# A change to a kernel

A Trainium2 kernel in Tile. Each change is traced through the code before it is run; then its result is given, and at the end why.

## The inputs

From the reference program:

~~~python
D_MODEL = 1024
BATCH = 1
SEQ = 1024
DEPTH = 1
DEC_BATCH = 1
DEC_SEQ = 64
PAST_LEN = 1024
CHUNK = 64
N_PREV_CHUNKS = 8
BAND_PAST = N_PREV_CHUNKS * CHUNK
BAND = BAND_PAST + CHUNK
HEAD_DIM = 64
H_A = 8
H_B = 8
WIDTH_A = H_A * HEAD_DIM
WIDTH_B = H_B * HEAD_DIM
MIX_WIDTH = WIDTH_A + WIDTH_B
IN_COLS = 3 * WIDTH_A + 3 * WIDTH_B + H_B
REL_CLIP = 128
Q_BLOCK = 128
N_MEM = 256
H_M = 4
HEAD_DIM_M = D_MODEL // H_M
D_FF = 2816
CONV_W = 3
EPS = 1e-6
kernel_name = "hybrid_chunk_band_fox_stream_step"
_drawn_inputs = setup_inputs
def setup_inputs(seed: int = 0) -> dict:
    key = jax.random.key(seed)
    ks = jax.random.split(key, 32)
    f32 = jnp.float32
    L = DEPTH
    la = min(BAND_PAST, PAST_LEN)
    def nrm(k, shape, scale=1.0):
        return jax.random.normal(k, shape, f32) * scale
    def gain(k, shape):
        return 1.0 + 0.1 * nrm(k, shape)
    return {
        'x_prompt': nrm(ks[0], (BATCH, SEQ, D_MODEL)),
        'x_sample': nrm(ks[1], (DEC_BATCH, DEC_SEQ, D_MODEL)),
        'cache_a_k': nrm(ks[2], (L, DEC_BATCH, la, H_A, HEAD_DIM)),
        'cache_a_v': nrm(ks[3], (L, DEC_BATCH, la, H_A, HEAD_DIM)),
        'cache_b_k': nrm(ks[4], (L, DEC_BATCH, PAST_LEN, H_B, HEAD_DIM)),
        'cache_b_v': nrm(ks[5], (L, DEC_BATCH, PAST_LEN, H_B, HEAD_DIM)),
        'cache_b_logf': jax.nn.log_sigmoid(3.0 + nrm(ks[6], (L, DEC_BATCH, PAST_LEN, H_B))),
        'cache_mem_k': nrm(ks[7], (L, DEC_BATCH, N_MEM, H_M, HEAD_DIM_M)),
        'cache_mem_v': nrm(ks[8], (L, DEC_BATCH, N_MEM, H_M, HEAD_DIM_M)),
        'state_conv': nrm(ks[9], (L, DEC_BATCH, CONV_W - 1, D_FF)),
        'mem_prompt': nrm(ks[10], (BATCH, N_MEM, D_MODEL)),
        'w_in': nrm(ks[11], (L, D_MODEL, IN_COLS), D_MODEL ** -0.5),
        'b_f': 3.0 + 0.1 * nrm(ks[12], (L, H_B)),
        'g_qa': gain(ks[13], (L, HEAD_DIM)),
        'g_ka': gain(ks[14], (L, HEAD_DIM)),
        'rel_bias': nrm(ks[15], (L, H_A, 2 * REL_CLIP + 1), 0.1),
        'g_qb': gain(ks[16], (L, HEAD_DIM)),
        'g_kb': gain(ks[17], (L, HEAD_DIM)),
        'w_o': nrm(ks[18], (L, MIX_WIDTH, D_MODEL), MIX_WIDTH ** -0.5),
        'g_norm1': gain(ks[19], (L, D_MODEL)),
        'g_norm2': gain(ks[20], (L, D_MODEL)),
        'g_mem': gain(ks[21], (L, D_MODEL)),
        'w_mq': nrm(ks[22], (L, D_MODEL, D_MODEL), D_MODEL ** -0.5),
        'w_mkv': nrm(ks[23], (L, D_MODEL, 2 * D_MODEL), D_MODEL ** -0.5),
        'g_mq': gain(ks[24], (L, HEAD_DIM_M)),
        'g_mk': gain(ks[25], (L, HEAD_DIM_M)),
        'w_mo': nrm(ks[26], (L, D_MODEL, D_MODEL), D_MODEL ** -0.5),
        'g_norm3': gain(ks[27], (L, D_MODEL)),
        'w_up': nrm(ks[28], (L, D_MODEL, 2 * D_FF), D_MODEL ** -0.5),
        'w_conv': nrm(ks[29], (L, CONV_W, D_FF), CONV_W ** -0.5),
        'b_conv': nrm(ks[30], (L, D_FF), 0.02),
        'w_down': nrm(ks[31], (L, D_FF, D_MODEL), D_FF ** -0.5),
    }
def setup_inputs(seed=0):
    import zlib
    import numpy as np
    out = dict(_drawn_inputs(seed))
    spreads = {}
    factors = {'cache_b_logf': 2.864,
     'g_qa': 7.228,
     'rel_bias': 8.0,
     'g_norm2': 4.99,
     'g_mq': 4.36,
     'b_conv': 5.477}
    for name, (base, spread) in spreads.items():
        noise = np.random.default_rng([zlib.crc32(name.encode()), seed]).standard_normal(out[name].shape)
        drawn = base * np.exp(spread * noise) if base else spread * noise
        out[name] = __import__('jax').numpy.asarray(drawn.astype(out[name].dtype))
    for name, factor in factors.items():
        out[name] = (out[name] * factor).astype(out[name].dtype)
    return out
~~~

## The kernel

This version passes the check below. Parts that the changes do not touch are left out, as marked.

~~~python
from contextlib import ExitStack
import concourse.bass as bass
import concourse.tile as tile
from concourse import mybir
from concourse._compat import with_exitstack
F32 = mybir.dt.float32
F32R = mybir.dt.float32r
ACT = mybir.ActivationFunctionType
ALU = mybir.AluOpType
AX = mybir.AxisListType
PSUM = bass.MemoryType.PSUM
DRAM = bass.MemoryType.DRAM
P = 128
T = 1024
S = 64
N = T + S
D = 1024
KT = 8
NT = T // P
NF = 22
PAIRS = (0, 1, 2, 3, 4, 5, 6, 7)
SAMPLES = (4, 7, 5, 6, 0, 1, 3, 2)
SLOW = 7
LEFT = (0, 0, 0, 15)
PER = (4, 8, 9, 12, 6, 5, 6, 0, 0)
STAGE, MIXES = 4, 8
EPS = 1e-6
NEG = -1e30
# ... lines 29 to 34 stand in the diff
    act, dve, pool, pe = nc.scalar, nc.vector, nc.gpsimd, nc.tensor
    def f32(ap):
        return ap.bitcast(F32)
    act.preload_act_table_set("natural_log_exp_and_others")
    const = ctx.enter_context(tc.tile_pool(name="const", bufs=1, side="left"))
    dram = ctx.enter_context(tc.tile_pool(name="dram", bufs=1, space=DRAM))
    ident = const.tile([P, P], F32, name="ident")
    pool.memset(ident, 0.0)
    pool.affine_select(out=ident, in_=ident, compare_op=ALU.not_equal, fill=1.0, base=0,
                       pattern=[[-1, P]], channel_multiplier=1)
    gcol = const.tile([P, 4, KT], F32, name="gcol")
# ... lines 46 to 51 left out
    mixd = dram.tile([8, P, T], F32, name="mixd")
    sqk = dram.tile([8, S, 512], F32, name="sqk")
    sv = dram.tile([8, S, P], F32, name="sv")
    rows = dram.tile([8, P, 769], F32, name="rows")
    negc = dram.tile([8, T], F32, name="negc")
    negs = dram.tile([8, N], F32, name="negs")
    def rsq(pl, ms, out, n, rows=P):
        y = pl.tile([rows, n], F32, name="rsq_y", bufs=3)
        a = pl.tile([rows, n], F32, name="rsq_a", bufs=3)
        act.activation(y, ms, ACT.Ln)
        act.activation(y, y, ACT.Exp, scale=-0.5)
        dve.tensor_tensor(a, ms, y, op=ALU.mult)
        dve.scalar_tensor_tensor(a, a, -0.5, y, op0=ALU.mult, op1=ALU.mult)
        dve.scalar_tensor_tensor(out, a, 1.5, y, op0=ALU.add, op1=ALU.mult)
    small = ctx.enter_context(tc.tile_pool(name="small", bufs=1, side="left"))
    rstd1 = small.tile([P, 9], F32, name="rstd1")
    eps1 = small.tile([P, 9], F32, name="eps1")
    ssq = small.tile([P, 9], F32, name="ssq")
    flog = small.tile([P, 9, 8], F32, name="flog")
    ctok = small.tile([P, NT, 8], F32, name="ctok")
    stok = small.tile([P, 4], F32, name="stok")
    msum, rmem, emem = (small.tile([P, 2], F32, name=x) for x in ("msum", "rmem", "emem"))
# ... lines 74 to 80 stand in the diff
    def bank(tag):
        return ps.tile([P, 512], F32, name=tag, bufs=1 if tag in ("tq", "O") else 2)
    left = ExitStack()
    xp = left.enter_context(tc.tile_pool(name="xp", bufs=1, side="left"))
    wp = left.enter_context(tc.tile_pool(name="wp", bufs=1, side="left"))
    x2 = [xp.tile([P, KT, T], F32R, name=f"x{n}") for n in ("hi", "lo")]
    xs = xp.tile([P, KT, 2, S], F32R, name="xs")
    def load_w(p, k):
        nw = 392 if p == 0 else 384
        raw = wp.tile([P, 392], F32, name="wraw", bufs=4)
        nc.sync.dma_start(raw[:, :nw], i["w0"][k] if p == 0 else i["w1"][p - 1, k])
        return raw
    def split_w(p, k, raw):
        nw = 392 if p == 0 else 384
        hi = wp.tile([P, 392], F32R, name="whi", bufs=12)
        lo = wp.tile([P, 392], F32R, name="wlo", bufs=12)
        act.copy(hi[:, :nw], raw[:, :nw])
        e = dve if k % 2 and (p == 0 or k > 3) else pool
        e.tensor_tensor(lo[:, :nw], raw[:, :nw], f32(hi[:, :nw]), op=ALU.subtract)
        return hi, lo
    def split_x(hi, lo, raw, k):
        if k % 2:
            pool.tensor_scalar(hi, raw, gcol[:, 0, k:k + 1], 1.0, op0=ALU.mult, op1=ALU.mult)
        else:
            act.activation(hi, raw, ACT.Copy, scale=gcol[:, 0, k:k + 1])
        dve.scalar_tensor_tensor(lo, raw, gcol[:, 0, k:k + 1], f32(hi), op0=ALU.mult, op1=ALU.subtract)
    def mem_stats():
        for t in range(2):
            xn = wk.tile([P, N], F32, name="s", bufs=4)
# ... lines 110 to 119 left out
    def stats_end(t0, t1):
        ms = wk.tile([P, 9], F32, name="ms1", bufs=2)
# ... lines 122 to 128 left out
            raw = f32(wk.tile([P, 4, 2, P], F32R, name=("pth", "ptl")[z], bufs=2)).rearrange("p k a t -> p k (a t)")
# ... lines 130 to 133 left out
    def split_col(c, k, raw):
        dst = [xs[:, k, a] for a in range(2)] if c == 4 else [a[:, k, c * 256:(c + 1) * 256] for a in x2]
        split_x(*dst, raw[:, k % 4], k)
    def columns(c, z, raw=None):
        raw = raw or load_x(c, z)
# ... lines 139 to 148 left out
        raw = wa.tile([P, T], F32, name="bias", bufs=2)[:, :784].rearrange("p (k c) -> p k c", k=2)
# ... lines 150 to 166 left out
    class Group:
        def __init__(self):
            self.kh = wa.tile([P, 2, 256], F32R, name="kh", bufs=5)
            self.kl = wa.tile([P, 2, 256], F32R, name="kl", bufs=5)
            self.v = wa.tile([P, 2, 2, 2, 64], F32R, name="v", bufs=5)
            self.q = wa.tile([P, 2, 256], F32R, name="q", bufs=2)
    groups = {}
    def squares(src, rows):
        sq = wk.tile([P, 256], F32, name="sq", bufs=2)
# ... lines 176 to 193 left out
    def gained(hi, lo, src, g, rows=slice(0, P)):
        act.activation(hi, src, ACT.Copy, scale=g)
        dve.scalar_tensor_tensor(lo, src[rows], g[rows], f32(hi[rows]), op0=ALU.mult, op1=ALU.subtract)
    def pieces(n, size, one):
# ... lines 198 to 207 left out
    def place(main, subs):
        for n, f in enumerate(main):
            f()
            for at, g in subs:
                if at == n:
                    g()
    def proj(p, t, subs):
# ... lines 215 to 218 left out
        pj = bank("pj")
# ... lines 220 to 223 left out
        raw = wa.tile([P, 256], F32, name="qkraw", bufs=2)
        act.copy(raw, pj[:, 0:256])
        sq = squares(pj[:, 0:256], P)
# ... lines 227 to 236 left out
        def turn():
            tq = bank("tq").rearrange("p (a b) -> p a b", a=4)
# ... lines 239 to 253 left out
    def proj_sample(p, subs):
        nw = 392 if p == 0 else 384
        pj = bank("pj")
# ... lines 257 to 262 left out
        sq = squares(sm[:, 0:256], S)
# ... lines 264 to 299 left out
        for c0 in range(0, 9, 4):
# ... lines 301 to 308 left out
        for n, dst in ((T, negc), (N, negs)):
# ... lines 310 to 346 left out
        def __init__(self, p, g, h):
            self.p, self.g, self.h = p, g, h
            self.lo = max(0, 2 * g - 4) if p < 4 else 0
# ... lines 350 to 388 left out
        def values(self):
            (a0, a1), (b0, b1) = self.window(0), self.window(1)
            blocks = list(range(a0, b1 + 1))
            self.full = [b for b in blocks if b0 <= b <= a1]
            self.last = blocks[-1]
            self.pts = {}
            r = []
            chunks = [blocks[c:c + 4] for c in range(0, len(blocks), 4)]
            for n, ch in enumerate(chunks):
                r += [lambda ch=ch: self.turn(ch, 0), lambda ch=ch: self.turn(ch, 1)]
                if n:
                    r.append(lambda ch=chunks[n - 1]: self.sum(ch))
            return r + [lambda ch=chunks[-1]: self.sum(ch)]
        def turn(self, ch, j):
            if ch[0] not in self.pts:
                hi = wk.tile([P, 4, 2, P], F32R, name="pth", bufs=2)
                lo = wk.tile([P, 4, 2, P], F32R, name="ptl", bufs=2)
# ... lines 406 to 442 left out
    todo, late, turns, ends, extra, held = [], [], [], [], [], []
    def substeps(slow=False):
        sc = todo[0].scores() if todo else []
# ... lines 446 to 449 left out
        first = held[:]
# ... lines 451 to 495 left out
    left = ExitStack()
    mp = left.enter_context(tc.tile_pool(name="mp", bufs=1, side="left"))
    kmd = dram.tile([4, 2, P, 256], F32, name="kmd")
    vmd = dram.tile([2, P, T], F32, name="vmd")
    mem = [mp.tile([P, KT, 256], F32R, name=f"m{n}") for n in ("hi", "lo")]
# ... lines 501 to 503 left out
        raw = wk.tile([P, N], F32, name="s", bufs=4)[:, :1024].rearrange("p (k t) -> p k t", k=4)
# ... lines 505 to 508 left out
        raw = mp.tile([P, 4, 256], F32, name="mwraw", bufs=2)
# ... lines 510 to 512 left out
        raw = wraw[n, y // 2][:, 2 * (y % 2):2 * (y % 2) + 2]
        hi = mp.tile([P, 2, 256], F32R, name="mwhi", bufs=6)
        lo = mp.tile([P, 2, 256], F32R, name="mwlo", bufs=6)
# ... lines 516 to 528 left out
    def mem_end(n, t):
        pj = mpj.pop((n, t))[:, :256]
        kv = mp.tile([P, 256], F32, name="kv", bufs=2)
        kvs[n, t] = kv
        rows_ = slice(t * P, (t + 1) * P)
        cols = slice((n % 4) * 256, (n % 4 + 1) * 256)
        if n < 4:
            ms = mp.tile([P, 1], F32, name="mms", bufs=2)
            r = mp.tile([P, 1], F32, name="mr", bufs=2)
            sq = wk.tile([P, 256], F32, name="sq", bufs=2)
# ... lines 539 to 547 left out
    def mem_turn(n, t):
        kv = kvs.pop((n, t))
        if n < 4:
            tq = bank("PT").rearrange("p (a b) -> p a b", a=4)
# ... lines 552 to 556 left out
    class Sample:
        def __init__(self, p):
            self.p = p
            self.ctx = 512 if p < 4 else T
            self.nc = self.ctx // 512
            self.ck, self.cv = (i["cak"], i["cav"]) if p < 4 else (i["cbk"], i["cbv"])
        def load(self):
            p, n = self.p, self.ctx + S
            self.qd = mq.tile([S, 4, P], F32, name="sqd", bufs=2)
            nc.sync.dma_start(self.qd.rearrange("t h d -> t (h d)"), sqk[p])
            self.vraw = mq.tile([S, 2, 64], F32, name="svn", bufs=2)
            nc.sync.dma_start(self.vraw.rearrange("t h d -> t (h d)"), sv[p])
            b = self.s = wk.tile([P, N], F32, name="s", bufs=4)
            for h in range(2):
                r = slice(h * S, h * S + S)
                if p < 4:
                    nc.sync.dma_start(b[r, :n], toeplitz(2 * p + h, S, n))
                else:
                    nc.sync.dma_start(b[r, :n], negs[2 * (p - 4) + h:2 * (p - 4) + h + 1].broadcast_to([S, n]))
            self.kraw, self.craw, self.kc, self.vc = [], [], {}, []
            for h in range(2):
                raw = mq.tile([P, T], F32, name="kraw", bufs=3)[:, :self.ctx]
                nc.sync.dma_start(raw, self.ck[2 * (p % 4) + h])
                self.kraw.append(raw)
            for c in range(self.nc):
                raw = mq.tile([P, 4, 2, 64], F32, name="vraw", bufs=3)
                nc.sync.dma_start(raw.rearrange("p k h d -> p (k h d)"), self.cv[p % 4, c])
                self.craw.append(raw)
        def prep(self):
# ... lines 586 to 589 left out
            tq = bank("tq").rearrange("p (a b) -> p a b", a=4)
# ... lines 591 to 603 left out
        def splitk(self, h):
            k = self.kraw.pop(0)
            for c in range(self.nc):
                raw = k[:, c * 512:(c + 1) * 512]
                hi = mq.tile([P, 512], F32R, name="kchi", bufs=4)
                lo = mq.tile([P, 512], F32R, name="kclo", bufs=4)
# ... lines 610 to 644 left out
        def turn(self, c):
# ... lines 646 to 648 left out
            rows_, n = (S, 1) if last else (P, 4)
            pt = bank("PT").rearrange("p (a b) -> p a b", a=4)
            hi = wk.tile([P, 4, 2, P], F32R, name="pth", bufs=2)[:, :, c % 2]
            lo = wk.tile([P, 4, 2, P], F32R, name="ptl", bufs=2)[:, :, c % 2]
# ... lines 653 to 657 left out
        def sum(self, c):
            last = c == self.nc
            if c == 0:
                self.op = ps.tile([P, 2, P], F32, name="O", bufs=1).rearrange("p a b -> p (a b)")
            rows_, n = (S, 1) if last else (P, 4)
# ... lines 663 to 668 left out
                t = wk.tile([P, 64], F32, name="st", bufs=2)
# ... lines 670 to 674 left out
        def out(self):
            tq = bank("PT").rearrange("p (a b) -> p a b", a=4)
# ... lines 677 to 681 left out
    for u, (n, t) in enumerate(units):
        for c in range(4):
# ... lines 684 to 697 left out
            line.append(piece)
    line.append(lambda: mem_turn(*units[-1]))
    def step(n, subs):
        weave(line[:n], subs)
        del line[:n]
# ... lines 703 to 709 left out
        step(n, substeps())
    assert not (todo or late or turns or ends)
    heads.close()
    rest = ExitStack()
    mq = rest.enter_context(tc.tile_pool(name="mq", bufs=1, side="right"))
    smix = mq.tile([P, 8, S], F32, name="smix")
    samples = [Sample(p) for p in SAMPLES]
    samples[0].load()
# ... lines 718 to 725 stand in the diff
        def fetch(self):
            while len(self.raws) < 3 and self.n + len(self.raws) < len(srcs):
                raw = self.pl.tile([P, 4, P], F32, name="raw", bufs=3)
                nc.sync.dma_start(raw, srcs[self.n + len(self.raws)])
                self.raws.append(raw)
        def upto(self, n):
            while self.n < min(n, len(srcs)):
                raw = self.raws.pop(0)
                hi = self.pl.tile([P, 4, P], F32R, name="hi", bufs=4)
                lo = self.pl.tile([P, 4, P], F32R, name="lo", bufs=4)
                act.copy(hi, raw)
                pool.tensor_tensor(lo, raw, f32(hi), op=ALU.subtract)
                self.tiles[self.n] = hi, lo
                self.n += 1
                self.fetch()
        def done(self, j):
            self.tiles.pop(j)
            self.upto(j + 5)
    def gemm(out, j, x, c, end):
        c0, cn = CHUNKS[c]
        def piece(k):
            w = stream.tiles[j + k // 4]
            for n, (a, b) in enumerate(SPLIT):
                pe.matmul(out()[:, :cn], w[a][:, k % 4], x[b][k][:, c0:c0 + cn], start=k == 0 and n == 0, stop=k == KT - 1 and n == 2)
            if end and k % 4 == 3:
                stream.done(j + k // 4)
        return [lambda k=k: piece(k) for k in range(KT)]
    class Product:
        def __init__(self, j, x, c, end, tag="pj"):
            self.tag, self.t = tag, None
            self.pieces = gemm(self.out, j, x, c, end)
        def out(self):
            if self.t is None:
                self.t = bank(self.tag)
            return self.t
    mixr = []
    first = [Product(2 * m, mixr, c, c == 2) for m, c in ((0, 0), (0, 1))]
    def parts(pl, name):
        return [[pl.tile([P, N + 4], F32R, name=f"{name}{x}{k}")[:, :N] for k in range(KT)] for x in range(2)]
    def open_left():
        nonlocal stream
        left.close()
        ha = late_left.enter_context(tc.tile_pool(name="ha", bufs=1, side="left"))
        stream = Stream(late_left.enter_context(tc.tile_pool(name="wr", bufs=1, side="left")))
# ... lines 770 to 787 left out
        return ha, [lambda k=k: split_load(k) for k in range(KT)], x
    old, mixes_todo, ha = [], [], None
    todo = first[:]
    for x in range(len(samples) + 1):
        if not line and ha is None:
            ha, mixes_todo, early_x = open_left()
        cur = samples[x] if x < len(samples) else None
        nxt = samples[x + 1] if x + 1 < len(samples) else None
# ... lines 796 to 804 left out
        del line[:PER[x]]
        if ha and not mixes_todo:
            stream.upto(4)
            if todo:
                main = todo.pop(0).pieces
        subs += mixes_todo[:MIXES]
        del mixes_todo[:MIXES]
# ... lines 812 to 817 left out
    for k in range(KT):
        act.copy(mixr[0][k][:, T:N], smix[:, k])
        dve.tensor_tensor(mixr[1][k][:, T:N], smix[:, k], f32(mixr[0][k][:, T:N]), op=ALU.subtract)
    rest.close()
    right.close()
    x1d = dram.tile([8, P, N], F32, name="x1d")
    xd = dram.tile([8, P, N], F32, name="x2d")
    hb = ctx.enter_context(tc.tile_pool(name="hb", bufs=1, side="right"))
    pl = ctx.enter_context(tc.tile_pool(name="pl", bufs=1, side="right"))
    ones = hb.tile([P, P], F32, name="ones")
    dve.memset(ones, 1.0)
    def wide():
        return [[t[:, k] for k in range(KT)] for t in (hb.tile([P, KT, N], F32R, name=x) for x in ("hhi", "hlo"))]
    BUFS = {"qhi": 2, "qlo": 2, "kvraw": 2, "s": 3}
# ... lines 832 to 847 stand in the diff
            if firsts and n == 0:
                xr = early_x
            else:
                nc.sync.dma_start(xr, res[m, :, c0:c0 + cn])
# ... lines 852 to 858 stand in the diff
            nc.sync.dma_start(out[m, :, c0:c0 + cn], xo)
            hi, lo = (nxt[z][m][:, c0:c0 + cn] for z in range(2))
            act.activation(hi, xo, ACT.Copy, scale=gcol[:, gi, m:m + 1])
            dve.scalar_tensor_tensor(lo, xo, gcol[:, gi, m:m + 1], f32(hi), op0=ALU.mult, op1=ALU.subtract)
            if m == 0:
                act.activation(acc[c][:, :cn], xo, ACT.Square, scale=1.0 / 32)
            else:
# ... lines 866 to 873 stand in the diff
    h2 = wide()
    def after_o(c, acc):
        c0, cn = CHUNKS[c]
        st = bank("PT").rearrange("p (t z) -> p t z", z=2)
        for t in range(3):
# ... lines 879 to 885 stand in the diff
    nc.sync.dma_start(gq, i["g_mq"])
    dve.tensor_scalar(gq, gq, 1.0 / 16, None, op0=ALU.mult)
    oT = parts(ha, "a")
    kv, kvraw = {}, {}
    def kv_src(h, what):
        if what[0] == "k":
            return (kmd if what[1] == "P" else i["cmk"])[h].rearrange("d p t -> p d t")
        return (vmd if what[1] == "P" else i["cmv"])[:, :, h * 256:(h + 1) * 256].rearrange("b p d -> p b d")
    def load_kv(h, what):
        kvraw[h, what] = f32(tmp("kvraw", [P, 2, 256]))
        nc.sync.dma_start(kvraw[h, what], kv_src(h, what))
    def split_kv(h, what):
        raw = kvraw.pop((h, what))
        kv[h, what] = [tmp(what + x, [P, 2, 256]) for x in "hl"]
        act.copy(kv[h, what][0], raw)
        pool.tensor_tensor(kv[h, what][1], raw, f32(kv[h, what][0]), op=ALU.subtract)
    class Mem:
        def __init__(self, h, c):
            self.h, self.c = h, c
            self.c0, self.cn = CHUNKS[c]
            self.rows = [min(P, self.cn - t * P) for t in range(3)]
            self.parts = [(0, 384, "P")] if c < 2 else [(0, 256, "P"), (256, 320, "S")]
        def query(self):
            self.q = [tmp(x, [P, 2, 384]) for x in ("qhi", "qlo")]
            self.sq = f32(tmp("sq", [P, 2, 384]))
            h, cn = self.h, self.cn
            r = []
            for d in range(2):
                g = Product(16 + 4 * h + 2 * d, h2, self.c, self.c == 2)
                def end(d=d, g=g):
# ... lines 916 to 924 left out
        def norm(self):
            st = bank("PT").rearrange("p (t z) -> p t z", z=2)
            ms = pl.tile([P, 3], F32, name="ms", bufs=2)
# ... lines 928 to 973 left out
        def value(self, d):
# ... lines 975 to 982 left out
            dst = [oT[z][2 * self.h + d][:, self.c0:self.c0 + self.cn] for z in range(2)]
# ... lines 984 to 999 left out
    for n, u in enumerate(mems):
        h, c = u.h, u.c
        a, b = (mems[n - 1] if n else None), (mems[n - 2] if n > 1 else None)
        subs = attending(a, b) + take()
        def move(h, what):
            split_kv(h, what)
            x = kinds.index((h, what)) + 2
            if x < len(kinds):
                load_kv(*kinds[x])
        if c == 0:
            subs.append((8, lambda: move(h, "kP")))
        elif c == 1:
            subs += [(5, lambda: move(h, "vP")), (14, lambda: move(h, "kS"))]
        else:
# ... lines 1014 to 1023 stand in the diff
        dve.tensor_scalar(ms, st, EPS, None, op0=ALU.add)
        act.activation(y, ms, ACT.Ln)
# ... lines 1026 to 1087 stand in the diff
            for j in range(1, 3):
# ... lines 1089 to 1132 stand in the diff
def in_order(tc):
    last = {}
    for ins in list(tc.nc.cur_bb.bb.instructions):
        engine = str(ins.engine).split(".")[-1]
        if ins.outs and engine in last:
            out = getattr(ins.outs[0], "bass_ap", None)
            if out is not None and f"{engine} {out.tensor.name.rpartition('_')[0]}" in ORDERED:
                tc.add_manual_dep(ins, last[engine], mybir.DependencyInfo(
                    mybir.DependencyClass.NoSync, mybir.DependencyReason.DATA), reason="order")
        last[engine] = ins.name
_OUTS = {
    "yT": (8, 128, 1088), "ak": (576, 512), "av": (576, 512), "bk": (1088, 512), "bv": (1088, 512),
    "logf": (1088, 8), "mk": (256, 1024), "mv": (256, 1024), "conv": (128, 22, 4),
}
def _pack(x):
# ... lines 1148 to 1150 left out
    r = {"xn": xn, "xT": xn.T.reshape(8, 128, 1088)}
    w = a["w_in"][0].reshape(8, 128, 3080)
    parts = []
    for p in range(8):
        base = 0 if p < 4 else 1536
        c = (p % 4) * 128
        parts.append(np.concatenate([w[:, :, base + s * 512 + c:base + s * 512 + c + 128] for s in range(3)], -1))
    r["w0"] = np.concatenate([parts[0], w[:, :, 3072:]], -1)
    r["w1"] = np.stack(parts[1:])
    r["gcol"] = np.stack([a[g][0].reshape(8, 128).T for g in ("g_norm1", "g_norm2", "g_norm3", "g_mem")])
# ... lines 1161 to 1183 left out
def _unpack(r):
    import numpy as np
    y = r["yT"].reshape(1024, 1088).T
    cv = r["conv"].transpose(1, 0, 2).reshape(2816, 4).T
# ... lines 1188 to 1211 left out
    for name, shape in _OUTS.items():
# ... lines 1213 to 1217 left out
~~~

## The check

Each version is built for the chip and then run in the instruction-level simulator with its race detector on. The run must end, and the outputs must be finite and agree with the reference within bounds. A version can fail by a data race, a semaphore race, a deadlock, NaN or inf, wrong values, a read of memory that it has not written, or a refusal by the build. The simulator fills memory that was never written with NaN and refuses most reads of bytes that still belong to an earlier tile. Tile gives a tile its slot at its first write; tiles of one tag take their slots in the order in which the code first writes them, while other ready work may be reordered; a deadlock over slots is found when the kernel is built. The race detector takes semaphore waits and drains, with what follows from them, as order. Queue order serves between TensorE's matmuls and transposes, except in the row-tile case below; on another engine it does not order a compute instruction's write after an earlier compute instruction's read, whatever the distance. It also counts as data races, when nothing orders them, two engines on one PSUM bank and 32-partition quadrant, reads included; two matmuls from different row tiles of one tiling mode into one bank and quadrant; and two Pool instructions in which different Q7 cores both read or both write the same 16 partitions, the cores being counted from each operand's start partition. A wait on an engine's compute instruction covers its earlier compute instructions. Most reads of SBUF or PSUM bytes last written under another tensor's name are refused, padding included.

## Change 1, to the kernel above

~~~diff
--- before.py
+++ after.py
@@ -29,6 +29,8 @@
 BIG = 3e38
 SPLIT = ((0, 0), (0, 1), (1, 0))
 CHUNKS = ((0, 384), (384, 384), (768, 320))
+H, Q = N // 2, N // 4
+ROWS = (0, 4, 1, 5, 2, 6, 3, 7)
 @with_exitstack
 def hybrid_step(ctx: ExitStack, tc: tile.TileContext, i: dict, o: dict):
     nc = tc.nc
@@ -74,7 +76,8 @@
     dve.memset(flog, 0.0)
     dve.memset(ssq, 1.0)
     right = ExitStack()
-    ps = ctx.enter_context(tc.tile_pool(name="ps", bufs=1, space=PSUM))
+    banks = ExitStack()
+    ps = banks.enter_context(tc.tile_pool(name="ps", bufs=1, space=PSUM))
     wk = right.enter_context(tc.tile_pool(name="wk", bufs=1, side="right"))
     heads = ExitStack()
     wa = heads.enter_context(tc.tile_pool(name="wa", bufs=1, side="right"))
@@ -718,8 +721,7 @@
     step(0, [samples[0].prep, lambda: samples[0].splitk(0)])
     late_left = ExitStack()
     stream = None
-    srcs = [i[n][m][:, 4 * c:4 * c + 4] for n, nm in (("w_o", 8), ("w_mq", 8), ("w_mo", 8)) for m in range(nm) for c in range(2)]
-    srcs += [i["w_up"][m][:, 4 * c:4 * c + 4] for f in range(NF) for m in (f, NF + f) for c in range(2)]
+    srcs = [i[n][m][:, 4 * c:4 * c + 4] for n, ms in (("w_o", range(8)), ("w_mq", range(8)), ("w_mo", ROWS)) for m in ms for c in range(2)]
     class Stream:
         def __init__(self, pl):
             self.pl, self.raws, self.tiles, self.n = pl, [], {}, 0
@@ -832,16 +834,17 @@
     def tmp(tag, shape):
         return pl.tile(shape, F32R, name=tag, bufs=BUFS.get(tag, 1))
     def row(tag, n=384):
-        shape = [P, 2, 384] if tag in ("qhi", "qlo") else [P, 2, 256]
+        shape = [P, 2, 384] if tag in ("qhi", "qlo", "sq", "pth", "ptl") else [P, 2, 256]
         return f32(tmp(tag, shape)).rearrange("p a b -> p (a b)")[:, :n]
     deferred = []
     def take():
         r = deferred[:]
         deferred.clear()
         return r
-    def project(j, x, order, firsts, res, out, nxt, gi, accs, after):
-        acc = [row(tag) for tag in accs]
-        for n, (m, c) in enumerate(order):
+    def project(j, x, order, rows_of, firsts, res, out, nxt, gi, accs, after, after_row):
+        acc = accs
+        for n, (w, c) in enumerate(order):
+            m = rows_of[w]
             c0, cn = CHUNKS[c]
             xr = row("qhi", 768)
             xr, xo = xr[:, 0:cn], xr[:, 384:384 + cn]
@@ -852,7 +855,7 @@
             if n < len(firsts):
                 g = firsts[n]
             else:
-                g = Product(j + 2 * m, x, c, c == 2, "PT" if firsts and n < 4 else "pj")
+                g = Product(j + 2 * w, x, c, c == 2, "PT" if firsts and n < 4 else "pj")
             yield g
             g = g.t[:, :cn]
             dve.tensor_tensor(xo, g, xr, op=ALU.add)
@@ -866,8 +869,10 @@
                 sq = row("qlo", cn)
                 act.activation(sq, xo, ACT.Square, scale=1.0 / 32)
                 pool.tensor_tensor(acc[c][:, :cn], acc[c][:, :cn], sq, op=ALU.add)
-            if m == KT - 1:
+            if w == KT - 1:
                 deferred.append((4, lambda c=c: after(c, acc[c])))
+            if c == 2:
+                after_row(m)
     ORDER = [(0, 0), (0, 1), (1, 0), (0, 2), (1, 1), (1, 2)] + [(m, c) for m in range(2, 8) for c in range(3)]
     e2 = hb.tile([P, 9], F32, name="e2")
     dve.memset(e2, 1.0)
@@ -879,7 +884,7 @@
             rows = min(P, cn - t * P)
             pe.matmul(st[:rows, t], acc[:, t * P:t * P + rows], ones[:, 0:2], start=True, stop=True)
             dve.tensor_scalar(e2[:rows, 3 * c + t:3 * c + t + 1], st[:rows, t, 0:1], EPS, EPS, op0=ALU.add, op1=ALU.mult)
-    for n, g in enumerate(project(0, mixr, ORDER, first, i["xT"], x1d, h2, 1, ("kSh", "kSl", "vSh"), after_o)):
+    for n, g in enumerate(project(0, mixr, ORDER, range(8), first, i["xT"], x1d, h2, 1, [row(x) for x in ("kSh", "kSl", "vSh")], after_o, lambda m: None)):
         if n > 1 or g in todo:
             place(g.pieces, take())
     gq = hb.tile([P, 2], F32, name="gq")
@@ -1014,10 +1019,9 @@
             subs.append((8, lambda: move(h, "vS")))
         place(u.query(), subs)
     h3 = wide()
-    norms = {}
-    def after_mo(c, acc):
-        cn = CHUNKS[c][1]
-        st = bank("PT")[:, :cn]
+    rs = []
+    def norm3(c, acc, st):
+        c0, cn = CHUNKS[c]
         pe.matmul(st, ones, acc[:, :cn], start=True, stop=True)
         ms, y, a = row("qlo", 768), row("qlo", 768), None
         ms, y, a = ms[:, 0:cn], ms[:, 384:384 + cn], y[:, 0:cn]
@@ -1026,62 +1030,183 @@
         act.activation(y, y, ACT.Exp, scale=-0.5)
         dve.tensor_tensor(a, ms, y, op=ALU.mult)
         dve.scalar_tensor_tensor(a, a, -0.5, y, op0=ALU.mult, op1=ALU.mult)
-        if c == 0:
-            norms[0] = f32(tmp("pth", [P, 2, 384])).rearrange("p a b -> p (a b)")
-            norms[1] = f32(tmp("ptl", [P, 2, 384])).rearrange("p a b -> p (a b)")
-        dve.scalar_tensor_tensor(rstd(c), a, 1.5, y, op0=ALU.add, op1=ALU.mult)
-    def rstd(c, a=0, b=None):
-        cn = CHUNKS[c][1]
-        return norms[c // 2][:, (c % 2) * 384 + a:(c % 2) * 384 + (cn if b is None else b)]
+        if not rs:
+            rs.extend(row(tag, 768)[:, :H] for tag in ("ptl", "pth"))
+        for z in range(2):
+            t0, t1 = max(c0, z * H), min(c0 + cn, z * H + H)
+            if t0 < t1:
+                dve.scalar_tensor_tensor(rs[z][:, t0 - z * H:t1 - z * H], a[:, t0 - c0:t1 - c0], 1.5, y[:, t0 - c0:t1 - c0],
+                                         op0=ALU.add, op1=ALU.mult)
+    last_norm = []
+    def after_mo(c, acc):
+        if c < 2:
+            norm3(c, acc, bank("PT")[:, :CHUNKS[c][1]])
+        else:
+            last_norm.append(acc)
+    def sum_of_halves(j):
+        (hi, lo), t = [z[j] for z in h3], row("sq", 768)[:, :H]
+        dve.tensor_tensor(t, f32(hi[:, :H]), f32(lo[:, :H]), op=ALU.add)
+        dve.tensor_tensor(t, f32(hi[:, H:]), t, op=ALU.subtract)
+        dve.tensor_tensor(t, f32(lo[:, H:]), t, op=ALU.add)
+        act.copy(hi[:, H:], t)
+        pool.tensor_tensor(lo[:, H:], t, f32(hi[:, H:]), op=ALU.subtract)
+    NAMES = ("X1", "Z1", "X2", "Z2", "Y1", "Y2", "Y3")
+    OPENS = {"X1": "X2", "Z1": "Z2", "Y1": "Y3"}
+    def parts_of(hi, lo, src, e):
+        act.copy(hi, src)
+        e.tensor_tensor(lo, src, f32(hi), op=ALU.subtract)
+        return hi, lo
+    class Side:
+        def __init__(self, places, srcs):
+            self.places, self.srcs = places, srcs
+        def load(self):
+            self.q = [p() for p in self.places]
+            for t, s in zip(self.q, self.srcs):
+                nc.sync.dma_start(t, s)
+    class Left(Side):
+        def source(self, what, e):
+            a11, a12, a21, a22 = self.q
+            if what == "Z1":
+                e.tensor_tensor(a21, a21, a22, op=ALU.add)
+            if what == "Z2":
+                e.tensor_tensor(a21, a21, a11, op=ALU.subtract)
+                e.tensor_tensor(a12, a12, a21, op=ALU.subtract)
+            if what == "Y2":
+                e.tensor_tensor(a11, a22, a21, op=ALU.subtract)
+            return {"X1": a11, "Z1": a21, "X2": a12, "Z2": a12, "Y1": a21, "Y2": a11, "Y3": a22}[what]
+    class Right(Side):
+        def source(self, what, e):
+            b11, b12, b21, b22 = self.q
+            if what == "Z1":
+                e.tensor_tensor(b12, b12, b11, op=ALU.subtract)
+            if what == "Y1":
+                e.tensor_tensor(b22, b22, b12, op=ALU.subtract)
+            if what == "Y2":
+                e.tensor_tensor(b11, b22, b11, op=ALU.subtract)
+            if what == "Y3":
+                e.tensor_tensor(b21, b21, b22, op=ALU.subtract)
+            return {"X1": b11, "Z1": b12, "X2": b21, "Z2": b22, "Y1": b22, "Y2": b11, "Y3": b21}[what]
+    lefts = [0]
+    def left_place():
+        n = lefts[0] % 7
+        lefts[0] += 1
+        if n < 4:
+            return [stream.pl.tile([P, 4, P], F32R, name=x, bufs=4).rearrange("p k c -> p (k c)") for x in ("hi", "lo")]
+        return [tmp(x, [P, 2, 256]).rearrange("p a b -> p (a b)") for x in (("vPh", "vPl"), ("kPh", "kPl"), ("kvraw", "kvraw"))[n - 4]]
+    def weight_raw(n):
+        if n % 2 == 0:
+            r = [lambda: stream.pl.tile([P, 4, P], F32, name="raw", bufs=3).rearrange("p k c -> p (k c)")] * 3
+            return r + [lambda: row("kSh", 512)]
+        return [lambda x=x: row(x, 512) for x in ("kSl", "vSh", "vSl", "sq")]
+    ups = []
+    for n in range(NF):
+        f = n // 2 + n % 2 * NF
+        quarters = [i["w_up"][m][:, 4 * c:4 * c + 4].rearrange("p k c -> p (k c)") for m in (f, f + NF // 2) for c in range(2)]
+        ups.append(Left(weight_raw(n), quarters))
+    order = [(0, x) for x in NAMES[:4]]
+    for n in range(NF):
+        nxt = [(n + 1, x) for x in NAMES[:4]] if n + 1 < NF else []
+        order += [(n, "Y1")] + nxt[:1] + [(n, "Y2")] + nxt[1:2] + [(n, "Y3")] + nxt[2:]
+    ops = {}
+    def prepare(g):
+        if g >= len(order):
+            return
+        n, what = order[g]
+        if n == 0 and what == "X1":
+            ups[0].load()
+            ups[1].load()
+        e = dve if what in ("Z1", "Y1", "Y3") else pool
+        ops[n, what] = parts_of(*left_place(), ups[n].source(what, dve), e)
+        if what == "Y3" and n + 2 < NF:
+            ups[n + 2].load()
+    AHEAD = 4
     last = attending(mems[-1], mems[-2])
-    for n, g in enumerate(project(32, oT, ORDER, [], x1d, xd, h3, 2, ("kPh", "kPl", "kSh"), after_mo)):
+    for n, g in enumerate(project(32, oT, ORDER, ROWS, [], x1d, xd, h3, 2, [row("kPh"), row("kPl"), early_x], after_mo,
+                                  lambda m: m > 3 and sum_of_halves(m - 4))):
         subs = [(at - 8 * n, f) for at, f in last if 0 <= at - 8 * n < 8] + take()
         if n == 2:
             subs += [(0, lambda: mems[-1].value(0)), (1, lambda: mems[-1].value(1))]
         place(g.pieces, subs)
-    rows_ = [ha.tile([P, N + 4], F32R, name=f"a{x}{k}") for x in range(2) for k in range(KT)]
-    y = [f32(r) for r in rows_[:8]]
-    acts = [[rows_[8 + 2 * b + z][:, :N] for z in range(2)] for b in range(2)]
-    gps = [f32(rows_[12 + b]) for b in range(2)]
-    ts = [f32(rows_[14 + b]) for b in range(2)]
-    cw = pl.tile([P, 2, 384], F32R, name="sq")
-    cw = f32(cw).rearrange("p a b -> p (a b)")
-    cw, cv, sc = (cw[:, a * NF:b * NF].rearrange("p (f j) -> p f j", f=NF) for a, b in ((0, 4), (4, 8), (8, 10)))
+    for _, f in take():
+        f()
+    for g in range(AHEAD):
+        prepare(g)
+    banks.close()
+    ps = ctx.enter_context(tc.tile_pool(name="ps2", bufs=1, space=PSUM, reuse_waits="tile"))
+    def wide_bank():
+        return ps.tile([P, 2, 512], F32, name="W", bufs=4)
+    def both(w):
+        return w[:, :, :Q]
+    def halves(ap):
+        return ap.rearrange("p (z q) -> p z q", z=2)
+    def arow(n):
+        return ha.tile([P, N + 4], F32R, name=f"a{n // 8}{n % 8}")
+    trows = [[arow(4 * x + j) for j in range(4)] for x in range(3)]
+    def right(what, part, j):
+        if what in ("X1", "X2", "Z1", "Z2"):
+            k, c = {"X1": (j, 0), "X2": (j + 4, 0), "Z1": (j, H), "Z2": (j + 4, H)}[what]
+            return h3[part][k][:, c:c + H]
+        return trows[("Y1", "Y2", "Y3").index(what)][j][:, part * H:part * H + H]
+    xbanks = {}
+    def product(n, what, left, rights, c0=0, begin=True, end=True):
+        fresh = what in OPENS
+        if fresh and begin:
+            xbanks[n, what[0]] = wide_bank()
+        w = xbanks[n, what[0]]
+        k = len(rights)
+        final = what in OPENS.values()
+        for z in range(2):
+            for j in range(k):
+                for x, (a, b) in enumerate(SPLIT):
+                    pe.matmul(w[:, z, :Q], left(a, j), rights[j][b][:, z * Q:z * Q + Q],
+                              start=fresh and begin and j == 0 and x == 0, stop=final and end and j == k - 1 and x == 2, skip_group_check=True)
+        return w
+    scratch = [f32(arow(14 + z // 2))[:, (z % 2) * H:(z % 2) * H + H] for z in range(4)]
+    def t2(j):
+        e = pool if j == 3 else dve
+        t, (h1, l1), (h2_, l2) = scratch[j], [z[j][:, H:] for z in h3], [z[j + 4][:, H:] for z in h3]
+        e.tensor_tensor(t, f32(h1), f32(l1), op=ALU.add)
+        e.tensor_tensor(t, f32(h2_), t, op=ALU.subtract)
+        e.tensor_tensor(t, f32(l2), t, op=ALU.add)
+        parts_of(right("Y1", 0, j), right("Y1", 1, j), t, e)
+    def t34(what, j):
+        t = scratch[j]
+        if what == "Y2":
+            u = row(("qhi", "qlo")[j % 2], 768)[:, :H]
+            hi, lo = [z[j][:, :H] for z in h3]
+            dve.tensor_tensor(u, t, f32(hi), op=ALU.subtract)
+            dve.tensor_tensor(u, u, f32(lo), op=ALU.subtract)
+        else:
+            u = t
+            hi, lo = [z[j + 4][:, :H] for z in h3]
+            dve.tensor_tensor(u, f32(hi), t, op=ALU.subtract)
+            dve.tensor_tensor(u, u, f32(lo), op=ALU.add)
+        parts_of(right(what, 0, j), right(what, 1, j), u, pool)
+    gps = [f32(arow(12 + z)) for z in range(2)]
+    cst = f32(tmp("s", [P, 256]))
+    cw, cv, sc = (cst[:, a * NF:b * NF].rearrange("p (f j) -> p f j", f=NF) for a, b in ((0, 4), (4, 8), (8, 10)))
     nc.sync.dma_start(cw, i["conv"])
     nc.sync.dma_start(sc, i["state"])
-    def segments(c):
-        c0, cn = CHUNKS[c]
-        return [(c0, c0 + cn, 2)] if c < 2 else [(c0, T, 2), (T, N, 4)]
-    class Tile:
+    ad = dram.tile([NF, P, N], F32, name="ad")
+    LATER = ((0, T - H, 0), (T - H, H, 2))
+    class Gate:
         def __init__(self, f):
-            self.f = f
-            self.a = acts[f % 2]
-            self.todo = [(m, c) for m in range(8) for c in range(3)]
-            self.raw = []
-        def load_down(self):
-            for z in range(2):
-                raw = f32(tmp("kvraw", [P, 2, 256])).rearrange("p a b -> p (a b)")
-                nc.sync.dma_start(raw, i["w_down"][self.f, :, z * 512:(z + 1) * 512])
-                self.raw.append(raw)
-        def split_down(self):
-            b = self.f % 2
-            tags = (("kPh", "kPl", "vPh", "vPl"), ("kSh", "kSl", "vSh", "vSl"))[b]
-            self.wd = [[tmp(tags[2 * x + z], [P, 2, 256]).rearrange("p a b -> p (a b)") for z in range(2)] for x in range(2)]
-            for z in range(2):
-                act.copy(self.wd[0][z], self.raw[z])
-                pool.tensor_tensor(self.wd[1][z], self.raw[z], f32(self.wd[0][z]), op=ALU.subtract)
-        def run(self, prev):
-            f = self.f
-            gp, t = gps[f % 2], ts[f % 2]
-            self.load_down()
-            pool.memset(gp[:, 0:2], 0.0)
-            pool.tensor_copy(gp[:, T + 2:T + 4], sc[:, f])
-            for c in range(3):
-                g = Product(48 + 4 * f, h3, c, c == 2)
-                place(g.pieces, [(3, lambda: prev and prev.down(2)), (7, lambda: prev and prev.down(2))] + take())
-                c0 = CHUNKS[c][0]
-                for a, b, sh in segments(c):
-                    dve.tensor_tensor(gp[:, a + sh:b + sh], g.t[:, a - c0:b - c0], rstd(c, a - c0, b - c0), op=ALU.mult)
+            self.f = (f, f + NF // 2)
+            self.t = None
+        def begin(self):
+            for z, f in enumerate(self.f):
+                pool.memset(gps[z][:, 0:2], 0.0)
+                pool.tensor_copy(gps[z][:, T + 2:T + 4], sc[:, f])
+        def first(self, z, src, e):
+            e.tensor_tensor(out_of(gps[z][:, 2:2 + H], src), src, rs_of(0, src), op=ALU.mult)
+        def later(self, z, src):
+            for a, b, s in LATER:
+                pool.tensor_tensor(gps[z][:, 2 + H + a + s:2 + H + b + s], src[:, a:b], rs[1][:, a:b], op=ALU.mult)
+        def conv(self, z):
+            f, gp = self.f[z], gps[z]
+            if z == 0:
+                self.t = [f32(arow(14 + z)) for z in range(2)]
+            t = self.t[z]
             pool.tensor_copy(cv[:, f, 0:2], gp[:, T:T + 2])
             pool.tensor_copy(cv[:, f, 2:4], gp[:, N + 2:N + 4])
             act.activation(t[:, 0:N + 2], gp[:, 0:N + 2], ACT.Identity, scale=cw[:, f, 0:1], bias=cw[:, f, 3:4])
@@ -1089,44 +1214,135 @@
                 dve.scalar_tensor_tensor(t[:, 0:N + 2], gp[:, j:N + 2 + j], cw[:, f, j:j + 1], t[:, 0:N + 2],
                                          op0=ALU.mult, op1=ALU.add)
             act.activation(t[:, 0:N + 2], t[:, 0:N + 2], ACT.Silu)
-            for c in range(3):
-                c0 = CHUNKS[c][0]
-                for a, b, sh in segments(c):
-                    pool.tensor_tensor(t[:, a + sh - 2:b + sh - 2], t[:, a + sh - 2:b + sh - 2], rstd(c, a - c0, b - c0), op=ALU.mult)
-            for c in range(3):
-                c0, cn = CHUNKS[c]
-                g = Product(48 + 4 * f + 2, h3, c, c == 2)
-                place(g.pieces, [(3, lambda: prev and prev.down(2)), (7, lambda: prev and prev.down(2))] + take())
-                r = row("qhi", cn)
-                for a, b, sh in segments(c):
-                    dve.tensor_tensor(r[:, a - c0:b - c0], g.t[:, a - c0:b - c0], t[:, a + sh - 2:b + sh - 2], op=ALU.mult)
-                act.copy(self.a[0][:, c0:c0 + cn], r)
-                pool.tensor_tensor(self.a[1][:, c0:c0 + cn], r, f32(self.a[0][:, c0:c0 + cn]), op=ALU.subtract)
-            self.split_down()
-        def down(self, n):
-            f = self.f
-            for m, c in self.todo[:n]:
-                c0, cn = CHUNKS[c]
-                d = bank(("PT", "O", "PT", "tq")[(m * 3 + c) % 4])
-                for z, (x, w) in enumerate(SPLIT):
-                    pe.matmul(d[:, :cn], self.wd[x][m // 4][:, (m % 4) * P:(m % 4 + 1) * P], self.a[w][:, c0:c0 + cn], start=z == 0, stop=z == 2)
-                dst = y[m][:, c0:c0 + cn]
-                if f == 0:
-                    xr = row("qlo", cn)
-                    nc.sync.dma_start(xr, xd[m, :, c0:c0 + cn])
-                    dve.tensor_tensor(dst, d[:, :cn], xr, op=ALU.add)
+            pool.tensor_tensor(t[:, 0:H], t[:, 0:H], rs[0], op=ALU.mult)
+            for a, b, s in LATER:
+                pool.tensor_tensor(t[:, H + a + s:H + b + s], t[:, H + a + s:H + b + s], rs[1][:, a:b], op=ALU.mult)
+    def out_of(ap, src):
+        return halves(ap) if len(src.shape) == 3 else ap
+    def rs_of(z, src):
+        return halves(rs[z]) if len(src.shape) == 3 else rs[z]
+    class Value:
+        def __init__(self, gate):
+            self.f, self.gate = gate.f, gate
+        def begin(self):
+            pass
+        def first(self, z, src, e):
+            t = self.gate.t[z]
+            e.tensor_tensor(out_of(t[:, 0:H], src), src, out_of(t[:, 0:H], src), op=ALU.mult)
+            nc.sync.dma_start(ad[self.f[z], :, 0:H], t[:, 0:H])
+        def later(self, z, src):
+            t = self.gate.t[z]
+            for a, b, s in LATER:
+                pool.tensor_tensor(t[:, H + a + s:H + b + s], src[:, a:b], t[:, H + a + s:H + b + s], op=ALU.mult)
+                nc.sync.dma_start(ad[self.f[z], :, H + a:H + b], t[:, H + a + s:H + b + s])
+        def conv(self, z):
+            pass
+    users = []
+    for n in range(NF):
+        users.append(Gate(n // 2) if n % 2 == 0 else Value(users[-1]))
+    sums = {}
+    def finish(n, what, w):
+        u, w = users[n], both(w)
+        if what == "X1":
+            u.begin()
+            sums[n] = [row("qhi", 768)[:, :H], None, None]
+            act.copy(halves(sums[n][0]), w)
+        x1, z1, z2 = sums[n]
+        if what == "Z1":
+            z1 = sums[n][1] = row("qlo", 768)[:, :H]
+            dve.tensor_tensor(halves(z1), w, halves(x1), op=ALU.add)
+        if what == "X2":
+            u.first(0, w, dve)
+        if what == "Z2":
+            z2 = sums[n][2] = row("qlo", 768)[:, :H]
+            dve.tensor_tensor(halves(z2), w, halves(x1), op=ALU.add)
+        if what == "Y1":
+            dve.tensor_tensor(halves(z2), w, halves(z2), op=ALU.add)
+            u.later(0, z2)
+            u.conv(0)
+        if what == "Y2":
+            dve.tensor_tensor(halves(z1), w, halves(z1), op=ALU.add)
+            u.later(1, z1)
+        if what == "Y3":
+            dve.tensor_tensor(halves(x1), w, halves(x1), op=ALU.add)
+            u.first(1, x1, pool)
+            u.conv(1)
+    for g, (n, what) in enumerate(order):
+        hi_lo = ops.pop((n, what))
+        w = product(n, what, lambda a, j: hi_lo[a][:, j * P:(j + 1) * P], [[right(what, b, j) for b in range(2)] for j in range(4)])
+        prepare(g + AHEAD)
+        if g == 0:
+            norm3(2, last_norm[0], wide_bank()[:, 0, :CHUNKS[2][1]])
+            for j in range(4):
+                t2(j)
+        finish(n, what, w)
+        if g in (2, 4):
+            for j in range(4):
+                t34({2: "Y2", 4: "Y3"}[g], j)
+    nc.sync.dma_start(o["conv"], cv)
+    DOWN = ("X1", "X2", "Z1", "Z2", "Y1", "Y2", "Y3")
+    groups_ = [range(a, min(a + 2, NF // 2)) for a in range(0, NF // 2, 2)]
+    steps = [(g, what) for g in range(len(groups_)) for what in DOWN]
+    big = [f32(hb.tile([P, KT, N], F32R, name=x)).rearrange("p k t -> p (k t)") for x in ("hhi", "hlo")]
+    y = [f32(arow(n)) for n in (4, 5, 6, 7, 8, 9, 14, 15)]
+    x1s = [f32(arow(10 + m // 2))[:, (m % 2) * H:(m % 2) * H + H] for m in range(4)]
+    for m in range(8):
+        nc.sync.dma_start(y[m][:, :N], xd[m])
+    downs = {}
+    def load_down(f):
+        at = f % 4
+        acts = [lambda x=x: big[0][:, (4 * at + x) * H:(4 * at + x) * H + H] for x in range(4)]
+        ws = [lambda x=x: big[1][:, (4 * at + x) * 512:(4 * at + x) * 512 + 512] for x in range(4)]
+        f2 = f + NF // 2
+        wq = [i["w_down"][f, :, 0:512], i["w_down"][f2, :, 0:512], i["w_down"][f, :, 512:], i["w_down"][f2, :, 512:]]
+        downs[f] = Left(ws, wq), Right(acts, [ad[f, :, 0:H], ad[f, :, H:], ad[f2, :, 0:H], ad[f2, :, H:]])
+        for s in downs[f]:
+            s.load()
+    rights_ = [0]
+    def right_place():
+        n = rights_[0] % 6
+        rights_[0] += 1
+        t = arow((12, 13, 0, 1, 2, 3)[n])
+        return t[:, 0:H], t[:, H:2 * H]
+    down_ops = {}
+    def prepare_down(s, f, side):
+        g, what = steps[s]
+        if what == "X1" and side == 0:
+            load_down(f)
+        e = pool if side or what in ("X2", "Z2", "Y2") else dve
+        place = left_place if side == 0 else right_place
+        down_ops[s, f, side] = parts_of(*place(), downs[f][side].source(what, dve), e)
+    def jobs(s):
+        if s >= len(steps):
+            return []
+        return [lambda f=f, side=side: prepare_down(s, f, side) for f in groups_[steps[s][0]] for side in range(2)]
+    for f in jobs(0):
+        f()
+    for s, (g, what) in enumerate(steps):
+        todo = jobs(s + 1)
+        fs = groups_[g]
+        for m in range(4):
+            w = product(m, what, lambda a, j: down_ops[s, fs[j], 0][a][:, m * P:(m + 1) * P], [down_ops[s, f, 1] for f in fs])
+            for f in todo[:1]:
+                f()
+            del todo[:1]
+            w = both(w)
+            if what == "X1":
+                if g == 0:
+                    act.copy(halves(x1s[m]), w)
                 else:
-                    dve.tensor_tensor(dst, d[:, :cn], dst, op=ALU.add)
-                if f == NF - 1:
-                    nc.sync.dma_start(o["yT"][m, :, c0:c0 + cn], dst)
-            del self.todo[:n]
-    prev = None
-    for f in range(NF):
-        u = Tile(f)
-        u.run(prev)
-        prev = u
-    prev.down(24)
-    nc.sync.dma_start(o["conv"], cv)
+                    dve.tensor_tensor(halves(x1s[m]), w, halves(x1s[m]), op=ALU.add)
+                if g == len(groups_) - 1:
+                    for dst in (y[m][:, H:N], y[m + 4][:, 0:H], y[m + 4][:, H:N]):
+                        pool.tensor_tensor(dst, dst, x1s[m], op=ALU.add)
+                continue
+            k, c = {"X2": (m, 0), "Z1": (m + 4, H), "Z2": (m, H), "Y1": (m, H), "Y2": (m + 4, H), "Y3": (m + 4, 0)}[what]
+            dst = y[k][:, c:c + H]
+            dve.tensor_tensor(halves(dst), w, halves(dst), op=ALU.add)
+            if g == len(groups_) - 1 and what not in ("Z1", "Z2"):
+                nc.sync.dma_start(o["yT"][k, :, c:c + H], dst)
+        for f in todo:
+            f()
     late_left.close()
     in_order(tc)
 ORDERED = {"Activation xhi", "Pool xhi", "DVE xlo", "Activation whi", "DVE wlo", "Pool wlo", "SP wraw", "DVE v"}
~~~

### Trace

**Step 1, the hunks in order.**
- Constants: H = 544, Q = 272, ROWS.
- The PSUM pool `ps` moves into its own ExitStack `banks`.
- `srcs` loses the w_up tiles, and w_mo follows ROWS.
- `row` and `project`: wider "sq"/"pth"/"ptl" rows, a row permutation, accumulators passed in, and an `after_row` callback.
- The norm is split into `rs[0]`, `rs[1]`, and the norm of chunk 2 is delayed through `last_norm`.
- The up product becomes seven products per 2x2 block (X1, Z1, X2, Z2, Y1, Y2, Y3). Operands use tags hi/lo, vP*, kP*, kvraw, raw, kS*, vS*, sq. PSUM tag "W" has 4 buffers of two banks.
- Gate and Value use rows a12, a13 (`gps`) and a16, a17 (`scratch`, then `t`). Activations go to DRAM `ad`.
- Down uses the same seven products over 11 pairs of f in groups of two, with `y`, `x1s`, `big`, and `arow` tiles from pool `ha`, which is opened with bufs=1.

**Step 2, weight order.** Does the stream still match its consumers? In `project`, `Product(j + 2 * w, ...)` indexes by w while `m = rows_of[w]` names the output row. Stream tile 32 + 2w holds w_mo[ROWS[w]]. For w=1, m=4, tiles 34 and 35 are w_mo[4], halves 0 and 1. Last: w=7, m=7, tiles 46 and 47, where `srcs` ends. These match.

**Step 3, halves.** `sum_of_halves(m - 4)` runs after chunk 2 of rows 4 to 7. For m=4 that is ORDER entry (1,2), and row 0's chunk 2 was entry (0,2), earlier. It overwrites h3[0][:, 544:] with B12 - B11, which `right("Z1", ...)` reads. No later instruction needs the old B12: `t34("Y2")` forms T2 - B11 = B22 - B12. This holds.

**Step 4, up algebra.** Z1 takes S1 = a21 + a22. Z2 makes a21 = S2 = S1 - a11 and a12 = a12 - S2, after X2 was split from the old a12. Y2 is a22 - S2 = a11 - a21. Y3 is a22 times (b21 - T2), that is -P4. In `finish`, z2 = P1+P5+P3+P6 (C12), z1 = P1+P5+P6+P7 (C22), x1 = P1+P6+P7-P4 (C21), and the X bank holds P1+P2 (C11). All four agree with the product.

**Step 5, PSUM groups.** Each z half of a "W" tile is 512 fp32, one bank, and its own `start` falls on j=0, x=0 of X1, Z1 or Y1. X2 then accumulates where the bits are set. The Trainium skill's PSUM page allows a synchronised read of a partial sum in the middle of a group, and Tile orders engines on a bank. Up needs at most X, Z, Y and the next block's X open: at (1,Z1), Z of block 0 was already read by finish(0,Z2). The norm's extra tile is brief. Four buffers suffice there.

**Step 6, operand places.** `left_place` has seven places: four in hi/lo, then vP, kP, and the kvraw pair. Up calls it 22 * 7 = 154 times, so down begins again at place 0. With AHEAD = 4, operand g+4 takes the place of g-3, whose product was emitted before it. At the middle and the end this runs the same way.

**Step 7, `arow` calls.** Each `arow(n)` call makes a new tile of tag a{n//8}{n%8}, and the pool gives one slot. `trows` calls 0 to 11 once each and `gps` calls 12 and 13 once each. But `scratch = [f32(arow(14 + z // 2))... for z in range(4)]` calls arow(14) for z=0 and again for z=1. The slices suggest a shared row, but the calls make two tiles over one slot. scratch[1]'s first write, in `t2(1)`, must await the release of scratch[0], whose last access is `t34("Y3", 0)` at g == 4. That later chain needs only T2 of row 0, h3 and u rows, so reordering might get past it. Is there a place where reordering cannot?

**Step 8, `x1s`.** `x1s = [f32(arow(10 + m // 2))... for m in range(4)]` calls arow(10) for m=0 and m=1, and arow(11) for m=2 and m=3. x1s[0] is first written at group 0, X1, m=0 by `act.copy(halves(x1s[m]), w)`. It is accessed at X1 of every group, the last being group 5, where `pool.tensor_tensor(dst, dst, x1s[m], ...)` reads it. So its slot comes free only after group 5's X1. x1s[1]'s first write is group 0, X1, m=1, and needs that slot.

Can group 5's X1 with m=0 be reached without that copy?
- The X2 matmul of group 0, m=1 writes the same "W" tile the blocked copy reads, so it must wait.
- Step 1 (X2) operands are jobs 2 and 3, places 2 and 3 of tags hi/lo. Their slots come free only after the matmuls of all four m, so they stay held.
- Job 9 (step 4, Y1) is the next user of place 2 and cannot get its slot.
- Group 1's X1 is step 7, jobs 14 and 15. Job 14's hi is first written after job 9's in code order of that tag, so it is blocked too.
- Group 1's X1, m=0 therefore never runs, x1s[0] never releases, and the copy into x1s[1] waits for ever.

The cycle closes whatever else is reordered.

**Step 9, remaining places.** Down algebra: Z1 to C22, Z2 to C12, Y1 to C12, Y2 to C22, Y3 to C21, with P1 added to those three in the last group. `wq` gives a11, a12, a21, a22 in order. Output DMAs follow each block's last addition. `y` calls eight distinct rows once each. `early_x` is allocated in left-out lines, and its use as an accumulator cannot be checked further. GpSimd reads no PSUM: `first(1, x1, pool)` and `later` take SBUF rows, while `first(0, w, dve)` is on VectorE.

**Step 10, weighing.** The algebra, flags and operand rings hold. The `x1s` cycle occurs on every schedule, and slots are settled when the kernel is built, before any simulated value. The `scratch` pair has the same shape and may stop the build sooner. The forecast is a deadlock over slots.

Verdict before the run: it deadlocks (chance of passing: 5 in 100).

### Result

The version deadlocked.

~~~text
DeadlockException: Deadlock detected!
Tile a12_20122 (needed by I-20197, InstTensorCopy from kernel.py::1332) is waiting for a slot of tag 'a12' (without tag= or offset=, a tile's tag is its name) of pool 'ha' (bufs=1); all of that tag's slots are held by a12_20121.
Tile a13_20124 (needed by I-20232, InstTensorCopy from kernel.py::1332) is waiting for a slot of tag 'a13' (without tag= or offset=, a tile's tag is its name) of pool 'ha' (bufs=1); all of that tag's slots are held by a13_20123.
Tile a00_20406 (needed by I-20408, InstTensorCopy from kernel.py::1056) is waiting for a slot of tag 'a00' (without tag= or offset=, a tile's tag is its name) of pool 'ha' (bufs=1); all of that tag's slots are held by a00_20194.
Tile a01_20440 (needed by I-20442, InstTensorCopy from kernel.py::1056) is waiting for a slot of tag 'a01' (without tag= or offset=, a tile's tag is its name) of pool 'ha' (bufs=1); all of that tag's slots are held by a01_20229.
Tile a02_20700 (needed by I-20701, InstTensorCopy from kernel.py::1056) is waiting for a slot of tag 'a02' (without tag= or offset=, a tile's tag is its name) of pool 'ha' (bufs=1); all of that tag's slots are held by a02_20477.
Tile a03_20735 (needed by I-20736, InstTensorCopy from kernel.py::1056) is waiting for a slot of tag 'a03' (without tag= or offset=, a tile's tag is its name) of pool 'ha' (bufs=1); all of that tag's slots are held by a03_20514.
Tile vPh_20751 (needed by I-20754, InstTensorCopy from kernel.py::1056) is waiting for a slot of tag 'vPh' (without tag= or offset=, a tile's tag is its name) of pool 'pl' (bufs=1); all of that tag's slots are held by vPh_20495.
Tile kPh_20786 (needed by I-20789, InstTensorCopy from kernel.py::1056) is waiting for a slot of tag 'kPh' (without tag= or offset=, a tile's tag is its name) of pool 'pl' (bufs=1); all of that tag's slots are held by kPh_20531.
[cut]
~~~

## Trying a fix

Step 8 found it: a12_20122, needed by the copy I-20197 at line 1332, is `x1s[1]` waiting for `x1s[0]`, a12_20121; a13_20124 and a13_20123 are the other pair. Each row needs one tile, cut twice. `scratch` has the slip too, unnamed before the cut.

~~~diff
--- before.py
+++ after.py
@@ -1162,5 +1162,5 @@
                               start=fresh and begin and j == 0 and x == 0, stop=final and end and j == k - 1 and x == 2, skip_group_check=True)
         return w
-    scratch = [f32(arow(14 + z // 2))[:, (z % 2) * H:(z % 2) * H + H] for z in range(4)]
+    scratch = [r[:, z * H:z * H + H] for r in [f32(arow(n)) for n in (14, 15)] for z in range(2)]
     def t2(j):
         e = pool if j == 3 else dve
@@ -1286,5 +1286,5 @@
     big = [f32(hb.tile([P, KT, N], F32R, name=x)).rearrange("p k t -> p (k t)") for x in ("hhi", "hlo")]
     y = [f32(arow(n)) for n in (4, 5, 6, 7, 8, 9, 14, 15)]
-    x1s = [f32(arow(10 + m // 2))[:, (m % 2) * H:(m % 2) * H + H] for m in range(4)]
+    x1s = [r[:, z * H:z * H + H] for r in [f32(arow(n)) for n in (10, 11)] for z in range(2)]
     for m in range(8):
         nc.sync.dma_start(y[m][:, :N], xd[m])
~~~

Four disjoint halves now lie in two tiles per list, so no half waits for its neighbour's release. Two halves take 1088 of 1092 columns, and no space is added. The gate's `t` still waits for `t34("Y3", ...)`, which needs nothing from the gate. The operand rings need four places of seven and four of six. The remaining risk is a fault hidden behind the build, above all in the new PSUM pool, `early_x` or the accuracy of the seven products. Chance of passing: 72 in 100.

The patched version passed the check.

The run confirms that one tile per row, cut into halves, cures the fault for the check; the patched version was not run on a chip. It adds no order and gives up no part of the change. The `x1s` hunk was not run without the `scratch` hunk, so the run does not prove that the `scratch` hunk was needed. `conv(0)` still stands before `t34("Y3", ...)` in the code at g == 4; the passing build shows that this needs no mending.

## Why change 1 failed

The code and the message bear out the rule: a slot is freed only after its tile's last access. Before the change, `rows_` called `ha.tile` once per name, so no two of its tiles contended for one slot.

The link that closes the cycle is in the right operands. With the `right_place` calls of the down product counted from 0, a00_20194 is the X2 operand (call 2), held because its products cannot finish; a00_20406 (call 8, Y1) waits for it. Group 1's X1 needs a00 again at call 14, so the later additions to and from `x1s[0]` are never reached and its slot is never freed.

On a chip. The build stops while the instructions are being ordered, so no program exists and nothing reaches a chip.

The trace in hindsight. The forecast of a deadlock was right, and step 8 decided it.

Step 1 is false in "rows a12, a13 (`gps`)": `arow(12)` and `arow(13)` are a14 and a15, while a12 and a13 are the `x1s` rows.

Step 8's link through place 2 of hi/lo is unsound: hi has four slots and a place is not a fixed one of them, so job 9 may take any slot that comes free. The row a00, with its one slot, gives the link that the message prints.

Step 7's doubt on `scratch` is settled: `x1s[0]` could take a12 only after the Y3 operand row from `arow(10)` was released, so the up product got past. Step 10's "may stop the build sooner" did not happen. The patched version no longer has the doubled `scratch` tiles.

Step 9 left `early_x` to left-out lines.

To carry over. When a change cuts slices from a tile, count the calls that make the tile: a call in the expression that cuts each slice makes one tile per slice. A tile beyond the tag's `bufs` waits until an earlier one has had its last access, and the build deadlocks if that access in turn depends on the waiting tile's first write.
